# A change to a kernel

A Trainium2 kernel in raw Bass. Each change is traced through the code before it is run; then its result is given, and at the end why.

## The inputs

From the reference program:

~~~python
D_MODEL = 2048
BATCH = 1
SEQ = 512
DEPTH = 1
HEAD_DIM = 128
N_Q_HEADS = 8
N_KV_HEADS = 2
GQA_GROUP = N_Q_HEADS // N_KV_HEADS
ATTN_WIDTH = N_Q_HEADS * HEAD_DIM
KV_WIDTH = N_KV_HEADS * HEAD_DIM
WINDOW = 128
BLOCK = 128
N_BUCKETS = 32
MAX_DISTANCE = 128
HY_WIDTH = D_MODEL - ATTN_WIDTH
HY_ORDER = 2
SHORT_CONV = 3
POS_BANDS = 16
POS_EMB = 1 + 2 * POS_BANDS
FILTER_HIDDEN = 64
FAST_DECAY_PCT = 0.3
SLOW_DECAY_PCT = 1.5
DECAY_TARGET = 1e-2
MIX_WIDTH = ATTN_WIDTH + HY_WIDTH
IN_COLS = ATTN_WIDTH + 2 * KV_WIDTH + (HY_ORDER + 1) * HY_WIDTH
NORM_GROUP = 128
N_KEYS = 128
N_EXPERTS = N_KEYS * N_KEYS
PEER_HEADS = 8
PEER_QDIM = 256
PEER_QHALF = PEER_QDIM // 2
PEER_TOPK = 16
PEER_CHUNK = 128
NEG = -1e30
kernel_name = "hymba_swa_hyena_peer_deepnorm"
_drawn_inputs = setup_inputs
def setup_inputs(seed: int = 0) -> dict:
    key = jax.random.key(seed)
    ks = iter(jax.random.split(key, 40))
    beta = (8.0 * DEPTH) ** (-0.25)
    def nrm(shape, scale):
        return jax.random.normal(next(ks), shape, jnp.float32) * scale
    L = DEPTH
    return {
        "x": nrm((BATCH, SEQ, D_MODEL), 1.0),
        "ln0_g": 1.0 + nrm((D_MODEL,), 0.02),
        "ln0_b": nrm((D_MODEL,), 0.02),
        "rel_bias": nrm((N_BUCKETS, N_Q_HEADS), 0.5),
        "w_in": nrm((L, D_MODEL, IN_COLS), D_MODEL ** -0.5),
        "sink": nrm((L, N_Q_HEADS), 0.5),
        "conv_w": nrm((L, SHORT_CONV, (HY_ORDER + 1) * HY_WIDTH), 0.6),
        "conv_b": nrm((L, (HY_ORDER + 1) * HY_WIDTH), 0.02),
        "f_w1": nrm((L, POS_EMB, FILTER_HIDDEN), POS_EMB ** -0.5),
        "f_b1": nrm((L, FILTER_HIDDEN), 0.1),
        "f_freq1": 1.0 + nrm((L, FILTER_HIDDEN), 0.1),
        "f_w2": nrm((L, FILTER_HIDDEN, FILTER_HIDDEN), FILTER_HIDDEN ** -0.5),
        "f_b2": nrm((L, FILTER_HIDDEN), 0.1),
        "f_freq2": 1.0 + nrm((L, FILTER_HIDDEN), 0.1),
        "f_w3": nrm((L, FILTER_HIDDEN, HY_ORDER * 2 * HY_WIDTH), FILTER_HIDDEN ** -0.5),
        "hy_bias": nrm((L, HY_ORDER, HY_WIDTH), 0.1),
        "mix_norm_g": 1.0 + nrm((L, MIX_WIDTH), 0.02),
        "w_out": nrm((L, MIX_WIDTH, D_MODEL), beta * MIX_WIDTH ** -0.5),
        "ln1_g": 1.0 + nrm((L, D_MODEL), 0.02),
        "ln1_b": nrm((L, D_MODEL), 0.02),
        "peer_wq": nrm((L, D_MODEL, PEER_HEADS * PEER_QDIM), D_MODEL ** -0.5),
        "peer_subkeys": nrm((L, 2, N_KEYS, PEER_QHALF), PEER_QHALF ** -0.5),
        "peer_u": nrm((L, N_EXPERTS, D_MODEL), D_MODEL ** -0.5),
        "peer_v": nrm((L, N_EXPERTS, D_MODEL), beta),
        "ln2_g": 1.0 + nrm((L, D_MODEL), 0.02),
        "ln2_b": nrm((L, D_MODEL), 0.02),
    }
def setup_inputs(seed=0):
    import zlib
    import numpy as np
    out = dict(_drawn_inputs(seed))
    spreads = {}
    factors = {'sink': 64.0, 'ln2_g': 8.071, 'ln2_b': 7.757}
    for name, (base, spread) in spreads.items():
        noise = np.random.default_rng([zlib.crc32(name.encode()), seed]).standard_normal(out[name].shape)
        drawn = base * np.exp(spread * noise) if base else spread * noise
        out[name] = __import__('jax').numpy.asarray(drawn.astype(out[name].dtype))
    for name, factor in factors.items():
        out[name] = (out[name] * factor).astype(out[name].dtype)
    return out
~~~

## The kernel

This version passes the check below. Parts that the changes do not touch are left out, as marked.

~~~python
import math
from contextlib import ExitStack
import numpy as np
import concourse.bass as bass
from concourse import mybir
F32 = mybir.dt.float32
F32R = mybir.dt.float32r
U32 = mybir.dt.uint32
ALU = mybir.AluOpType
ACT = mybir.ActivationFunctionType
AX_X = mybir.AxisListType.X
P = 128
D = 2048
T = 512
KC = D // P
TT = T // P
NQ, NKV = 8, 2
HY = 1024
HC = HY // P
IN_BLOCKS = NQ + 2 * NKV + 3 * HC
NFILT = 64
FB = 2 * T // P
PH, TOPK, NKEYS = 8, 16, 128
PAIRS = PH * TOPK
HALF = 1024
WB = 2 * HALF
RAW = 4
GROUPS = 32
GC = 4
GT = 64
# ... lines 31 to 37 left out
class Scope(ExitStack):
    def __init__(self, nc, at, prefix=""):
        super().__init__()
        self.prefix = prefix
        self.nc, self.at, self.base = nc, at, -(-nc.sbuf_base // 64) * 64
    def sb(self, name, shape, dt=F32):
        tile = self.nc.alloc_sbuf_tensor_at(self.prefix + name, shape, dt, offset=self.base + self.at)
        self.at += -(-4 * math.prod(shape[1:]) // 64) * 64
        assert self.base + self.at <= self.nc.sbuf_usable_end, name
# ... lines 47 to 49 left out
    def sem(self, name):
        sem = self.enter_context(self.nc.semaphore(self.prefix + name))
        self.callback(self.nc.sync.sem_clear, sem)
        return sem
def load_first_pieces(sp, raw, raw_landed, weights):
    for i in range(RAW):
        sp.dma_start(raw[:, i, :], weights[i // 2, :, i % 2, :]).then_inc(raw_landed[i], 16)
def split_product(pe, out, pairs, first, last):
    n = 3 * len(pairs)
    i = 0
    for s_hi, s_lo, m_hi, m_lo in pairs:
        for a, b in ((s_hi, m_hi), (s_hi, m_lo), (s_lo, m_hi)):
# ... lines 62 to 69 stand in the diff
        stats = s.sb(f"{name}_stats", [P, TT, 4, 6])
        minus_mean = s.sb(f"{name}_minus_mean", [P, TT])
        mv = s.sb(f"{name}_meanvar", [P, TT, 2])
        std = s.sb(f"{name}_std", [P, TT])
# ... lines 74 to 79 left out
        var_ready = s.sem(f"{name}_var_ready")
        std_ready = s.sem(f"{name}_std_ready")
        centred = s.sem(f"{name}_centred")
        y_ready = s.sem(f"{name}_y_ready")
# ... lines 84 to 90 stand in the diff
            sp.dma_start(gb[:, :], gain.partition_broadcast(P)).then_inc(params_landed, 16)
            sp.dma_start(bb[:, :], bias.partition_broadcast(P)).then_inc(params_landed, 16)
            if ahead is not None:
                load_first_pieces(sp, *ahead)
            if store is not None:
# ... lines 96 to 102 stand in the diff
            def link(ins):
                links[0] += 1
                ins.then_inc(chain, 1)
                dve.wait_ge(chain, links[0])
            dve.memset(eps[:, :], 1e-5).then_inc(eps_set, 1)
            def statistics(t):
                if x_landed is not None:
                    dve.wait_ge(x_landed[t], 16)
                for q in range(4):
                    ins = dve.bn_stats(stats[:, t, q, :], X[:, t, q * 512:(q + 1) * 512])
                link(ins)
                link(dve.bn_aggr(mv[:, t, :], stats[:, t, :, :]))
                dve.tensor_scalar(minus_mean[:, t:t + 1], mv[:, t, 0:1], -1.0, None, ALU.mult).then_inc(var_ready, 1)
            def normalise(t):
# ... lines 117 to 121 left out
                link(dve.scalar_tensor_tensor(X[:, t, :], X[:, t, :], rstd[:, t:t + 1], gb[:, :], ALU.mult, ALU.mult))
                dve.tensor_tensor(X[:, t, :], X[:, t, :], bb[:, :], ALU.add).then_inc(y_ready, 1)
            def low_parts(t):
                for q in range(4):
                    dve.wait_ge(hi_ready, 4 * t + q + 1)
                    hi = split[0][:, 4 * q:4 * q + 4, t * P:(t + 1) * P].bitcast(F32)
                    dve.tensor_tensor(split[1][:, 4 * q:4 * q + 4, t * P:(t + 1) * P],
# ... lines 129 to 131 left out
            for t in range(TT):
# ... lines 133 to 135 left out
                if split is not None and t >= 1:
                    low_parts(t - 1)
            if split is not None:
                low_parts(TT - 1)
        def high_parts(act, t):
            for q in range(4):
                act.wait_ge(bank_turned, 4 * t + q + 1)
                act.activation(split[0][:, 4 * q:4 * q + 4, t * P:(t + 1) * P],
                               turned[:, q, :].rearrange("p (k t) -> p k t", k=4), ACT.Copy).then_inc(hi_ready, 1)
            if alpha_after:
                act.activation(X[:, t, :], X[:, t, :], ACT.Copy, scale=ALPHA)
        @block.scalar
        def _(act):
            act.wait_ge(eps_set, 1)
            for t in range(TT):
                act.wait_ge(var_ready, t + 1)
                act.activation(std[:, t:t + 1], mv[:, t, 1:2], ACT.Sqrt, bias=eps[:, :]).then_inc(std_ready, 1)
                act.activation(X[:, t, :], X[:, t, :], ACT.Identity, bias=minus_mean[:, t:t + 1]).then_inc(centred, 1)
                if split is not None and t >= 1:
                    high_parts(act, t - 1)
            if split is not None:
                high_parts(act, TT - 1)
        if split is not None:
            @block.tensor
            def _(pe):
                for t in range(TT):
                    pe.wait_ge(y_ready, t + 1)
                    for q in range(4):
                        if t >= 1:
                            pe.wait_ge(lo_ready, 4 * (t - 1) + q + 1)
                        for k in range(4):
# ... lines 167 to 173 stand in the diff
        acc = s.ps(f"{name}_acc", [P, 2, 512])
        hi_ready = s.sem(f"{name}_hi_ready")
        lo_ready = s.sem(f"{name}_lo_ready")
        block_done = s.sem(f"{name}_block_done")
        bank_free = s.sem(f"{name}_bank_free")
        n_groups = n_blocks // 4
        block = s.enter_context(nc.Block())
        @block.sync
        def _(sp):
            def load(g, i):
                sp.dma_start(raw[:, i % RAW, :], weights[g * 4 + i // 2, :, i % 2, :]).then_inc(raw_landed[i % RAW], 16)
            with sp.Fori(0, n_groups - 1) as g:
                for i in range(8):
                    sp.wait_ge(lo_ready, g * 8 + (i + 1))
                    load(g, i + RAW)
            for i in range(8 - RAW):
                sp.wait_ge(lo_ready, (n_groups - 1) * 8 + i + 1)
                load(n_groups - 1, i + RAW)
        @block.scalar
        def _(act):
            def high(g, j):
                for i in (2 * j, 2 * j + 1):
                    act.wait_ge(raw_landed[i % RAW], g * 32 + 16 * (i // RAW + 1))
                    act.activation(w_hi[:, j % 2, (i % 2) * HALF:(i % 2 + 1) * HALF], raw[:, i % RAW, :],
# ... lines 198 to 201 left out
                    act.activation(out[:, g * 4 + j, :], acc[:, j % 2, :], ACT.Copy).then_inc(bank_free, 1)
                    if j + 2 < nexts:
                        high(g, j + 2)
# ... lines 205 to 210 stand in the diff
        @block.vector
        def _(dve):
            with dve.Fori(0, n_groups) as g:
                for i in range(8):
                    dve.wait_ge(hi_ready, g * 8 + (i + 1))
                    at = (i // 2) % 2, slice((i % 2) * HALF, (i % 2 + 1) * HALF)
                    dve.tensor_tensor(w_lo[:, at[0], at[1]], raw[:, i % RAW, :], w_hi[:, at[0], at[1]].bitcast(F32),
                                      ALU.subtract).then_inc(lo_ready, 1)
        @block.tensor
        def _(pe):
            with pe.Fori(0, n_groups) as g:
                for j in range(4):
                    pe.wait_ge(lo_ready, g * 8 + (2 * j + 2))
                    pe.wait_ge(bank_free, g * 4 + (j + 1))
                    pairs = [(w_hi[:, j % 2, k * P:(k + 1) * P], w_lo[:, j % 2, k * P:(k + 1) * P],
                              x_hi[:, k, :], x_lo[:, k, :]) for k in range(KC)]
                    split_product(pe, acc[:, j % 2, :], pairs, True, True).then_inc(block_done, 1)
def opening_stage(nc, at, x_landed, a, X0, ident, ones, hidden, bias):
    with Scope(nc, at) as s:
# ... lines 230 to 237 left out
        cols = s.sb("filter_cols", [NFILT, 4])
# ... lines 239 to 253 left out
        block = s.enter_context(nc.Block())
        @block.sync
        def _(sp):
# ... lines 257 to 262 left out
            for i, col in enumerate((a["f_b1"], a["f_freq1"], a["f_b2"], a["f_freq2"])):
                sp.dma_start(cols[:, i:i + 1], col).then_inc(landed, 16)
            sp.dma_start(ident[:, :], a["ident"]).then_inc(constants_landed, 16)
# ... lines 266 to 268 left out
            sp.dma_start(bias_rows, rows[:, :].unsqueeze(1).to_broadcast([NQ, P, 512])).then_inc(rows_out, 16)
            sp.wait_ge(rows_out, 16)
            sp.dma_start(bias[:, :, :], bass.AP(bias_rows.tensor, P - 1, [[511, P], [P * 512, NQ], [1, 384]])
# ... lines 272 to 275 left out
        def _(pe):
            pe.wait_ge(tables, 48)
            pe.matmul(rows_acc[0:NQ, :], rb[:, :], onehot[:, :], start=True, stop=True).then_inc(rows_ps, 1)
            pe.wait_ge(landed, 16 * 7)
            pe.matmul(acc[0:NFILT, 0, :], w1s[:, :], z[:, :], start=True, stop=True).then_inc(summed, 1)
            pe.wait_ge(sines, 1)
            pe.matmul(acc[0:NFILT, 1, :], w2s[:, :], hidden[:, :], start=True, stop=True).then_inc(summed, 1)
        @block.vector
        def _(dve):
            links = [0]
            def link(ins):
                links[0] += 1
                ins.then_inc(chain, 1)
# ... lines 289 to 293 left out
            for i in range(2):
                dve.wait_ge(summed, i + 1)
                link(dve.tensor_scalar(arg[:, :], acc[0:NFILT, i, :], cols[:, 2 * i:2 * i + 1],
                                       cols[:, 2 * i + 1:2 * i + 2], ALU.add, ALU.mult))
                link(dve.tensor_scalar(turns[:, :], arg[:, :], 0.5 / math.pi, ROUND_MAGIC, ALU.mult, ALU.add))
                link(dve.tensor_scalar(turns[:, :], turns[:, :], ROUND_MAGIC, None, ALU.subtract))
                link(dve.scalar_tensor_tensor(arg[:, :], turns[:, :], -TWO_PI_HI, arg[:, :], ALU.mult, ALU.add))
                link(dve.scalar_tensor_tensor(arg[:, :], turns[:, :], -TWO_PI_LO, arg[:, :], ALU.mult, ALU.add))
# ... lines 302 to 304 left out
        def _(act):
            for t in range(TT):
                act.dma_start(X0[:, t, :], a["x"][t * P:(t + 1) * P, :]).then_inc(x_landed[t], 16)
            for i in range(2):
                act.wait_ge(reduced, i + 1)
                act.activation(hidden[:, :], arg[:, :], ACT.Sin).then_inc(sines, 1)
def attention_stage(nc, at, low_at, proj, mixT, ident, bias, sink, v_tok, x1_tok, taps_dram, tap_bias_dram):
    first = NQ + 2 * NKV
    with Scope(nc, at) as s, Scope(nc, low_at) as s2:
# ... lines 314 to 348 left out
        block = s.enter_context(nc.Block())
        SCALE = 1.0 / math.sqrt(P)
        TILES = [(n, kb) for n in range(TT) for kb in range(max(0, n - 1), min(TT, n + 2))]
        KEYS = [(P, 384), (0, 384), (0, 384), (0, 256)]
        PLACE = [(0, 0), (1, 0), (2, 0), (0, 256)]
        def scores(n):
            bank, at = PLACE[n]
# ... lines 356 to 359 left out
        def _(sp):
            sp.dma_start(taps[:, :, :], taps_dram).then_inc(tables, 16)
            sp.dma_start(tap_bias[:, :], tap_bias_dram).then_inc(tables, 16)
            sp.dma_start(sink_sb[:, :], sink.partition_broadcast(P)).then_inc(tables, 16)
# ... lines 364 to 413 left out
        def _(dve):
            links = [0]
            def link(ins):
                links[0] += 1
                ins.then_inc(chain, 1)
                dve.wait_ge(chain, links[0])
            def side_taps(j):
                src, dst = proj[:, first + j, :], target(j)
                dve.wait_ge(centre, j + 1)
                dve.scalar_tensor_tensor(dst[:, 1:T], src[:, 0:T - 1], taps[:, j, 0:1], dst[:, 1:T],
                                         ALU.mult, ALU.add).then_inc(left, 1)
                dve.wait_ge(left, j + 1)
                dve.scalar_tensor_tensor(dst[:, 0:T - 1], src[:, 1:T], taps[:, j, 2:3], dst[:, 0:T - 1],
                                         ALU.mult, ALU.add).then_inc(done, 1)
# ... lines 428 to 435 left out
            for i in range(NQ + 1):
                if i < NQ:
# ... lines 438 to 446 left out
                    dve.tensor_scalar(nm[:, b, :], m[:, b, :], sink_sb[:, i:i + 1], -1.0, ALU.max,
                                      ALU.mult).then_inc(max_ready, 1)
# ... lines 449 to 461 left out
        def _(act):
            act.wait_ge(tables, 48)
            def centre_tap(j):
# ... lines 465 to 468 left out
                act.activation(target(j), proj[:, first + j, :], ACT.Identity, scale=taps[:, j, 1:2],
                               bias=tap_bias[:, j:j + 1]).then_inc(centre, 1)
# ... lines 471 to 477 left out
            for i in range(NQ + 2):
                if i < NQ:
# ... lines 480 to 488 left out
                    act.activation(es[:, b, :], nm[:, b, :], ACT.Exp, bias=sink_sb[:, i:i + 1]).then_inc(exps, 1)
# ... lines 490 to 504 left out
def long_conv_stage(nc, at, o, proj, z_tok, x1_tok, mixT, hidden, idft, dft_dram, idft_dram, decay_dram, w3_dram,
                    hy_bias_dram, ones):
    first = NQ + 2 * NKV
    with Scope(nc, at, f"order{o}_") as s:
# ... lines 509 to 539 left out
        block = s.enter_context(nc.Block())
        def cols(c):
# ... lines 542 to 547 left out
        def _(sp):
            sp.dma_start(w3, w3_dram[:, o * 2048:(o + 1) * 2048]).then_inc(first_landed, 16)
            sp.dma_start(decay, decay_dram).then_inc(first_landed, 16)
            sp.dma_start(bias_row[:, :], hy_bias_dram[o:o + 1, :]).then_inc(first_landed, 16)
            if o == 0:
                sp.dma_start(dft, dft_dram).then_inc(dft_landed, 16)
                sp.dma_start(idft[:, :, :], idft_dram).then_inc(idft_landed, 16)
# ... lines 555 to 620 left out
        def _(dve):
            links = [0]
            def link(ins):
                links[0] += 1
                ins.then_inc(chain, 1)
                dve.wait_ge(chain, links[0])
            dve.wait_ge(first_landed, 16 * 3)
            for i, (t, d, c) in enumerate(JOBS):
                dve.wait_ge(h_ready, i + 1)
                dst = taps_f if d == 0 else taps_b
                dve.tensor_tensor(dst[:, t, cols(c)], acc[:, i % 4, :], decay[:, t, cols(c)],
                                  ALU.mult).then_inc(h_decayed, 1)
# ... lines 633 to 661 left out
            for i in range(8):
                dve.wait_ge(t_ready, i + 1)
                if o == 0:
                    c, t = i // 4, i % 4
                    ins = dve.tensor_tensor(z_tok[:, t, cols(c)], acc[:, i % 4, :], x1_tok[:, t, cols(c)], ALU.mult)
                else:
                    ins = dve.tensor_tensor(mixT[:, 8 + i, :], acc[:, i % 4, :], proj[:, first + i, :], ALU.mult)
                ins.then_inc(t_read, 1)
        @block.gpsimd
        def _(pool):
            for i in range(8):
                c, j = i // 4, i % 4
                pool.wait_ge(k_read, i + 1)
                nc.gpsimd.tensor_tensor(product(j, c), product(j, c), work[:, 0, :], ALU.subtract)
                nc.gpsimd.tensor_tensor(product(4 + j, c), product(4 + j, c), work[:, 1, :],
                                        ALU.add).then_inc(y_ready, 1)
        @block.scalar
        def _(act):
            for i, (t, d, c) in enumerate(JOBS):
                act.wait_ge(h_decayed, i + 1)
                if i >= 2:
                    act.wait_ge(abs_used, i - 1)
                src = taps_f if d == 0 else taps_b
                act.activation(work[:, i % 2, :], src[:, t, cols(c)], ACT.Abs).then_inc(abs_ready, 1)
            for i in range(2 * FB):
                act.wait_ge(u_ready, i + 1)
                act.activation(usp[:, i // 2, cols(i % 2)], acc[:, i % 4, :], ACT.Copy).then_inc(u_kept, 1)
def group_norm_stage(nc, at, mixT, mix_hi, mix_lo, gain_dram, group_rows_dram, group_cols_dram, ahead):
    with Scope(nc, at) as s:
        gain = s.sb("group_gain", [P, KC])
# ... lines 692 to 708 left out
        block = s.enter_context(nc.Block())
        @block.sync
        def _(sp):
            sp.dma_start(gain[:, :], gain_dram).then_inc(landed, 16)
            sp.dma_start(group_rows[:, :, :], group_rows_dram).then_inc(landed, 16)
            sp.dma_start(group_cols[:, :, :], group_cols_dram).then_inc(landed, 16)
            load_first_pieces(sp, *ahead)
        @block.scalar
        def _(act):
            for i in range(KC):
                if i >= 4:
                    act.wait_ge(summed, i - 3)
                act.activation(sq[:, i % 4, :], mixT[:, i, :], ACT.Square).then_inc(squared, 1)
            act.wait_ge(summed, KC)
            act.wait_ge(inverted, 1)
            act.activation(rms[:, :], sums[0:KC, :], ACT.Sqrt, bias=eps[:, :], scale=1.0 / P).then_inc(rooted, 1)
            for i in range(KC):
                act.wait_ge(normed, i + 1)
                act.activation(mix_hi[:, i, :], scaled[:, i, :], ACT.Copy).then_inc(high, 1)
        @block.tensor
        def _(pe):
            pe.wait_ge(landed, 16 * 3)
            for i in range(KC):
                pe.wait_ge(squared, i + 1)
                pe.matmul(sums[0:KC, :], group_rows[:, i, :], sq[:, i % 4, :], start=i == 0,
                          stop=i == KC - 1).then_inc(summed, 1)
            pe.wait_ge(inverted, 2)
            for i in range(KC):
                if i >= 4:
                    pe.wait_ge(normed, i - 3)
                pe.matmul(back[:, i % 4, :], group_cols[:, i, :], rms[:, :], start=True, stop=True).then_inc(spread, 1)
        @block.vector
        def _(dve):
# ... lines 742 to 749 left out
            for i in range(KC + 2):
                if i < KC:
                    dve.wait_ge(spread, i + 1)
                    dve.tensor_tensor(scaled[:, i, :], scaled[:, i, :], back[:, i % 4, :], ALU.mult).then_inc(normed, 1)
# ... lines 754 to 757 left out
def output_stage(nc, at, raw, raw_landed, X, x_dram, weights, mix_hi, mix_lo):
    with Scope(nc, at) as s:
# ... lines 760 to 762 left out
        x_landed = s.sem("wo_x_landed")
# ... lines 764 to 768 left out
        block = s.enter_context(nc.Block())
        @block.sync
        def _(sp):
            def load(g, i):
                sp.dma_start(raw[:, i % RAW, :], weights[g * 4 + i // 2, :, i % 2, :]).then_inc(raw_landed[i % RAW], 16)
            with sp.Fori(0, SLICES - 1) as g:
                for i in range(8):
                    sp.wait_ge(lo_ready, g * 8 + (i + 1))
                    load(g, i + RAW)
            for i in range(8 - RAW):
                sp.wait_ge(lo_ready, (SLICES - 1) * 8 + i + 1)
                load(SLICES - 1, i + RAW)
        @block.scalar
        def _(act):
            def high(g, j):
                for i in (2 * j, 2 * j + 1):
                    act.wait_ge(raw_landed[i % RAW], g * 32 + 16 * (i // RAW + 1))
# ... lines 786 to 792 left out
            act.dma_start(X[:, :, :], x_dram.rearrange("(t p) d -> p t d", p=P)).then_inc(x_landed, 16)
# ... lines 794 to 798 left out
        def add(dve, g):
            dve.wait_ge(x_landed, 16)
# ... lines 801 to 806 left out
        def _(dve):
            def low(g, i):
                dve.wait_ge(hi_ready, g * 8 + (i + 1))
                at = (i // 2) % 2, slice((i % 2) * HALF, (i % 2 + 1) * HALF)
                dve.tensor_tensor(w_lo[:, at[0], at[1]], raw[:, i % RAW, :], w_hi[:, at[0], at[1]].bitcast(F32),
                                  ALU.subtract).then_inc(lo_ready, 1)
            for i in range(4):
                low(0, i)
            for g in range(SLICES):
                for i in range(4, 12 if g + 1 < SLICES else 8):
                    if i == 10:
                        add(dve, g)
                    low(g, i)
                if g + 1 == SLICES:
                    add(dve, g)
        @block.tensor
        def _(pe):
            for g in range(SLICES):
                for j in range(4):
                    pe.wait_ge(lo_ready, g * 8 + 2 * j + 2)
                    for t in range(TT):
                        if j == 0 and g >= 2:
                            pe.wait_ge(bank_free, 4 * (g - 2) + t + 1)
                        rows = slice(t * P, (t + 1) * P)
                        pairs = [(mix_hi[:, 4 * j + k, rows], mix_lo[:, 4 * j + k, rows],
                                  w_hi[:, j % 2, k * 512:(k + 1) * 512], w_lo[:, j % 2, k * 512:(k + 1) * 512])
                                 for k in range(4)]
                        mm = split_product(pe, acc[:, (g % 2) * 4 + t, :], pairs, j == 0, j == 3)
                    mm.then_inc(block_done, 1)
def routing_stage(nc, at, raw, raw_landed, weights, x_hi, x_lo, subkeys, iotas, ident, i1T, i2T, gT):
    with Scope(nc, at) as s:
# ... lines 838 to 842 left out
        S = s.sb("key_scores", [P, 4, TT, NKEYS])
# ... lines 844 to 872 left out
        block = s.enter_context(nc.Block())
        @block.sync
        def _(sp):
            def load(g, i):
                sp.dma_start(raw[:, i % RAW, :], weights[g * 4 + i // 2, :, i % 2, :]).then_inc(raw_landed[i % RAW], 16)
            sp.dma_start(keysT[:, :, :], subkeys.rearrange("s d k -> d s k")).then_inc(landed, 16)
            sp.dma_start(iota16[:, :], iotas[:, 0:TOPK]).then_inc(landed, 16)
            with sp.Fori(0, N - 1) as g:
                for i in range(8):
                    sp.wait_ge(lo_ready, g * 8 + (i + 1))
                    load(g, i + RAW)
            for i in range(8 - RAW):
                sp.wait_ge(lo_ready, (N - 1) * 8 + i + 1)
                load(N - 1, i + RAW)
        @block.tensor
        def _(pe):
# ... lines 889 to 907 left out
            for x in range(3):
                for t in range(TT):
                    mm = pe.transpose(turn_acc[:, x, t * P:(t + 1) * P], picks[:, x, t, :], ident[:, :])
                mm.then_inc(turned, 1)
        @block.scalar
        def _(act):
            def high(g, j):
                for i in (2 * j, 2 * j + 1):
                    act.wait_ge(raw_landed[i % RAW], g * 32 + 16 * (i // RAW + 1))
                    act.activation(w_hi[:, j % 2, (i % 2) * HALF:(i % 2 + 1) * HALF], raw[:, i % RAW, :],
# ... lines 918 to 932 left out
            act.sem_inc(q_ready, 2)
            act.sem_inc(kept, 2)
# ... lines 935 to 943 left out
        def _(pool):
            with pool.Fori(0, N) as g:
                for i in range(8):
                    pool.wait_ge(hi_ready, g * 8 + (i + 1))
                    at = (i // 2) % 2, slice((i % 2) * HALF, (i % 2 + 1) * HALF)
                    nc.gpsimd.tensor_tensor(w_lo[:, at[0], at[1]], raw[:, i % RAW, :],
                                            w_hi[:, at[0], at[1]].bitcast(F32), ALU.subtract).then_inc(lo_ready, 1)
        @block.vector
        def _(dve):
            links = [0]
            def link(ins):
                links[0] += 1
                ins.then_inc(chain, 1)
# ... lines 957 to 977 left out
            def pick(h):
                dve.tensor_copy(best_f[:, :, 2 * h:2 * h + 2, :], best_i[:, :, 2 * h:2 * h + 2, :])
                for t in range(TT):
                    last = dve.tensor_tensor(cand[:, t, :].rearrange("p (a b) -> p a b", a=TOPK),
                                             best[:, t, 2 * h, :].unsqueeze(2).to_broadcast([P, TOPK, TOPK]),
                                             best[:, t, 2 * h + 1, :].unsqueeze(1).to_broadcast([P, TOPK, TOPK]),
# ... lines 984 to 990 left out
                dve.tensor_tensor(top[:, h, :, :], top[:, h, :, :],
                                  total[:, h, :].unsqueeze(2).to_broadcast([P, TT, TOPK]),
                                  ALU.subtract).then_inc(shifted, 1)
                dve.wait_ge(shifted, h + 1)
                for side in range(2):
                    link(dve.tensor_tensor(same[:, :, :, :], part_f[:, side, :, :].unsqueeze(3).to_broadcast([P, TT, TOPK, TOPK]),
                                           iota16[:, :].unsqueeze(1).unsqueeze(1).to_broadcast([P, TT, TOPK, TOPK]),
                                           ALU.is_equal))
                    link(dve.tensor_tensor(same[:, :, :, :], same[:, :, :, :],
                                           best_f[:, :, 2 * h + side, :].unsqueeze(2).to_broadcast([P, TT, TOPK, TOPK]),
                                           ALU.mult))
                    link(dve.tensor_reduce(picks[:, side, :, h * TOPK:(h + 1) * TOPK], same[:, :, :, :], AX_X, ALU.add))
            dve.sem_inc(ranked, 4)
# ... lines 1004 to 1011 left out
            for h in range(PH):
                last = dve.tensor_tensor(picks[:, 2, :, h * TOPK:(h + 1) * TOPK], top[:, h, :, :],
                                         total[:, h, :].unsqueeze(2).to_broadcast([P, TT, TOPK]), ALU.mult)
            last.then_inc(picked, 1)
# ... lines 1016 to 1022 stand in the diff
        cols = s.sb("pick_cols", [P, 3, GT])
        hot = s.sb("onehots", [P, SLOTS, 2, 4, NKEYS])
        G = s.sb("gate_tile", [P, 2, NKEYS, GT])
        acc = s.ps("gate_acc", [P, 4, 4, NKEYS])
        landed = s.sem("iota_landed")
# ... lines 1028 to 1036 stand in the diff
        @block.sync
        def _(sp):
            sp.dma_start(iota[:, :], iotas).then_inc(landed, 16)
            load_first_pieces(sp, *ahead)
            with sp.Fori(0, TILES // 2) as g:
# ... lines 1042 to 1070 stand in the diff
                                       start=True, stop=True)
                    mm.then_inc(used, 1)
# ... lines 1073 to 1084 stand in the diff
                act.sem_inc(stored[b], 16)
            with act.Fori(0, TILES // 2) as g:
                for b in range(2):
                    weight(g, b, 0)
                    act.wait_ge(stored[b], g * 16 + 16)
                    for m in range(BANKS):
                        if m + 1 < BANKS:
                            weight(g, b, m + 1)
# ... lines 1093 to 1099 stand in the diff
        G = s.sb("peer_gates", [P, 2, T // GT, 2 * GT])
        act_f = s.sb("peer_gated", [P, 2, T])
        act_hi = s.sb("peer_gated_hi", [P, GC, T], F32R)
        act_lo = s.sb("peer_gated_lo", [P, GC, T], F32R)
# ... lines 1104 to 1106 left out
        hi_ready = s.sem("peer_hi_ready")
        lo_ready = s.sem("peer_lo_ready")
# ... lines 1109 to 1111 left out
        gated_hi = s.sem("peer_gated_hi_ready")
        gated_lo = s.sem("peer_gated_lo_ready")
        out_ready = s.sem("peer_out_ready")
        out_free = s.sem("peer_out_free")
        block = s.enter_context(nc.Block())
        LAST = GROUPS - 1
        @block.sync
        def _(sp):
            def load(g, i):
                q, half = i // 2 % 8, i % 2
                src = u_dram if q < GC else v_dram
                sp.dma_start(raw[:, i % RAW, :], src[(g + i // 16) * GC + q % GC, :, half, :]
                             ).then_inc(raw_landed[i % RAW], 16)
            with sp.Fori(0, LAST) as g:
                for i in range(16):
                    sp.wait_ge(lo_ready, g * 16 + (i + 1))
                    load(g, i + RAW)
            for i in range(16 - RAW):
                sp.wait_ge(lo_ready, LAST * 16 + i + 1)
                load(LAST, i + RAW)
        @block.gpsimd
        def _(pool):
# ... lines 1134 to 1139 stand in the diff
                for k in range(2):
                    pool.wait_ge(gated, g * GC + (2 * k + 2 + 2))
                    load(g + 1, k)
        @block.scalar
        def _(act):
            def high(g, q):
                for i in (2 * q, 2 * q + 1):
                    act.wait_ge(raw_landed[i % RAW], g * 64 + 16 * (i // RAW + 1))
                    act.activation(w_hi[:, q % GC, (i % 2) * HALF:(i % 2 + 1) * HALF], raw[:, i % RAW, :],
                                   ACT.Copy).then_inc(hi_ready, 1)
            def steps(g, more):
# ... lines 1151 to 1153 left out
                    high(g, GC + j)
                if more:
                    for j in range(GC):
                        act.wait_ge(out_ready, g * 16 + (4 * j + 4))
                        high(g + 1, j)
            for j in range(GC):
                high(0, j)
            with act.Fori(0, LAST) as g:
                steps(g, True)
            steps(LAST, False)
        @block.vector
        def _(dve):
            def low(g, q):
                for i in (2 * q, 2 * q + 1):
                    dve.wait_ge(hi_ready, g * 16 + (i + 1))
                    part = slice((i % 2) * HALF, (i % 2 + 1) * HALF)
                    dve.tensor_tensor(w_lo[:, q % GC, part], raw[:, i % RAW, :], w_hi[:, q % GC, part].bitcast(F32),
                                      ALU.subtract).then_inc(lo_ready, 1)
            def steps(g, more):
                for j in range(GC):
# ... lines 1174 to 1176 left out
                    dve.tensor_tensor(act_f[:, j % 2, :].rearrange("p (n t) -> p n t", t=GT),
                                      pre[:, j % 2, :].rearrange("p (n t) -> p n t", t=GT),
                                      G[:, j // 2, :, (j % 2) * GT:(j % 2 + 1) * GT], ALU.mult).then_inc(gated, 1)
# ... lines 1180 to 1185 left out
                for j in range(GC):
                    for t in range(TT):
                        dve.wait_ge(out_ready, g * 16 + (4 * j + t + 1))
                        x = X[:, t, j * 512:(j + 1) * 512]
                        dve.tensor_tensor(x, x, acc[:, t, :], ALU.add).then_inc(out_free, 1)
                    if more:
                        low(g + 1, j)
            dve.sem_inc(gated, 2)
            dve.sem_inc(out_free, 4)
            for j in range(GC):
                low(0, j)
            with dve.Fori(0, LAST) as g:
                steps(g, True)
            steps(LAST, False)
        @block.tensor
        def _(pe):
            with pe.Fori(0, GROUPS) as g:
                for j in range(GC):
                    pe.wait_ge(lo_ready, g * 16 + (2 * j + 2))
                    pe.wait_ge(gated, g * GC + (j + 1))
                    pairs = [(w_hi[:, j, k * P:(k + 1) * P], w_lo[:, j, k * P:(k + 1) * P], x_hi[:, k, :],
                              x_lo[:, k, :]) for k in range(KC)]
# ... lines 1208 to 1224 left out
KB = 1024
def build(nc, a):
    W_AT = 137 * KB
    with Scope(nc, 0) as s:
        ident = s.sb("ident", [P, P])
        ones = s.sb("ones", [P, P])
# ... lines 1231 to 1236 stand in the diff
    with Scope(nc, 189 * KB) as s:
        raw = s.sb("raw_weights", [P, RAW, HALF])
        hidden = s.sb("filter_hidden", [NFILT, T])
# ... lines 1240 to 1249 stand in the diff
        x1_tok = s.sb("x1_tok", [P, TT, HY])
    attention_stage(nc, W_AT, 189 * KB, proj, mixT, ident, bias, a["sink"], z_tok, x1_tok, a["conv_w"], a["conv_b"])
    with Scope(nc, W_AT) as s:
        idft = s.sb("idft", [P, FB, T])
    for o in range(2):
        long_conv_stage(nc, W_AT + 16 * KB, o, proj, z_tok, x1_tok, mixT, hidden, idft, a["dft"], a["idft"], a["decay"],
                        a["f_w3"], a["hy_bias"], ones)
    with Scope(nc, 65 * KB) as s:
        mix_hi = s.sb("mix_hi", [P, KC, T], F32R)
        mix_lo = s.sb("mix_lo", [P, KC, T], F32R)
    with Scope(nc, 1 * KB) as s:
        X = s.sb("residual", [P, TT, D])
        h_hi = s.sb("h1T_hi", [P, KC, T], F32R)
        h_lo = s.sb("h1T_lo", [P, KC, T], F32R)
        i1T = s.sb("i1T", [P, T])
        i2T = s.sb("i2T", [P, T])
        gT = s.sb("gT", [P, T])
    with Scope(nc, 0, "w_out_") as s:
        raw_landed = [s.sem(f"landed{i}") for i in range(RAW)]
        group_norm_stage(nc, W_AT, mixT, mix_hi, mix_lo, a["mix_g"], a["group_rows"], a["group_cols"],
                         ahead=(raw, raw_landed, a["w_out"]))
        output_stage(nc, W_AT, raw, raw_landed, X, a["h0_dram"], a["w_out"], mix_hi, mix_lo)
    with Scope(nc, 0, "peer_wq_") as s:
        raw_landed = [s.sem(f"landed{i}") for i in range(RAW)]
        norm_stage(nc, W_AT, "norm1", X, a["ln1_g"], a["ln1_b"], split=(h_hi, h_lo), ident=ident, alpha_after=True,
                   ahead=(raw, raw_landed, a["peer_wq"]))
        routing_stage(nc, 103 * KB, raw, raw_landed, a["peer_wq"], h_hi, h_lo, a["subkeysT"], a["iota"], ident, i1T, i2T,
# ... lines 1277 to 1286 stand in the diff
    large = 8 + (np.log(np.maximum(n, 1).astype(np.float32) / np.float32(8)) / np.float32(math.log(16.0))
                 * np.float32(8)).astype(np.int32)
    return np.where(rel > 0, nb, 0) + np.where(n < 8, n, np.minimum(large, nb - 1))
def constants():
    c = {"ident": np.eye(P), "ones": np.ones((P, P)), "iota": np.tile(np.arange(P), (P, 1))}
# ... lines 1292 to 1319 left out
def layouts(i):
# ... lines 1321 to 1325 left out
    u = i["peer_u"][0].reshape(NKEYS, P, KC, P).transpose(0, 3, 2, 1).reshape(NKEYS, P, 2, HALF)
    a = {
        "x": i["x"][0], "ln0_g": i["ln0_g"], "ln0_b": i["ln0_b"], "rel_bias": i["rel_bias"],
        "w_in": by_columns(i["w_in"][0]), "sink": i["sink"][0],
# ... lines 1330 to 1337 left out
        "subkeysT": i["peer_subkeys"][0].transpose(0, 2, 1), "peer_u": u,
        "peer_v": by_slices(i["peer_v"][0]).reshape(-1, P, 2, HALF),
        "ln2_g": i["ln2_g"][0], "ln2_b": i["ln2_b"][0],
    }
    return {k: np.ascontiguousarray(v) for k, v in a.items()}
def kernel(**inputs):
# ... lines 1344 to 1350 left out
    a["h0_dram"] = nc.dram_tensor("h0_dram", (T, D), F32).ap()
    a["bias_rows"] = nc.dram_tensor("bias_rows", (NQ, P, 512), F32).ap()
    a["g_dram"] = nc.dram_tensor("g_dram", (T // GT, P, NKEYS // 2, 2 * GT), F32).ap()
# ... lines 1354 to 1356 left out
~~~

## The check

Each version is built for the chip and then run in the instruction-level simulator with its race detector on. The run must end, and the outputs must be finite and agree with the reference within bounds. A version can fail by a data race, a semaphore race, a deadlock, NaN or inf, wrong values, a read of memory that it has not written, or a refusal by the build. The simulator fills memory that was never written with NaN and refuses most reads of bytes that still belong to an earlier tile. The race detector takes semaphore waits and drains, with what follows from them, as order. Queue order serves between TensorE's matmuls and transposes, except in the row-tile case below; on another engine it does not order a compute instruction's write after an earlier compute instruction's read, whatever the distance. It also counts as data races, when nothing orders them, two engines on one PSUM bank and 32-partition quadrant, reads included; two matmuls from different row tiles of one tiling mode into one bank and quadrant; and two Pool instructions in which different Q7 cores both read or both write the same 16 partitions, the cores being counted from each operand's start partition. A wait on an engine's compute instruction covers its earlier compute instructions. Most reads of SBUF or PSUM bytes last written under another tensor's name are refused, padding included.

## Change 1, to the kernel above

~~~diff
--- before.py
+++ after.py
@@ -62,8 +62,8 @@
             mm = pe.matmul(out, a, b, start=first and i == 0, stop=last and i == n - 1)
             i += 1
     return mm
-def norm_stage(nc, at, name, X, gain, bias, x_landed=None, split=None, ident=None, store=None, alpha_after=False,
-               ahead=None):
+def norm_stage(nc, at, name, X, gain, bias, x_landed=None, split=None, ident=None, store=None, stored=None,
+               alpha_after=False, ahead=None):
     with Scope(nc, at) as s:
         gb = s.sb(f"{name}_gain", [P, D])
         bb = s.sb(f"{name}_bias", [P, D])
@@ -84,7 +84,6 @@
         bank_turned = s.sem(f"{name}_bank_turned")
         hi_ready = s.sem(f"{name}_hi_ready")
         lo_ready = s.sem(f"{name}_lo_ready")
-        stored = s.sem(f"{name}_stored")
         block = s.enter_context(nc.Block())
         @block.sync
         def _(sp):
@@ -96,7 +95,6 @@
                 for t in range(TT):
                     sp.wait_ge(y_ready, t + 1)
                     sp.dma_start(store[t * P:(t + 1) * P, :], X[:, t, :]).then_inc(stored, 16)
-                sp.wait_ge(stored, 16 * TT)
         @block.vector
         def _(dve):
             links = [0]
@@ -167,7 +165,7 @@
                             c = 4 * q + k
                             mm = pe.transpose(turned[:, q, k * P:(k + 1) * P], X[:, t, c * P:(c + 1) * P], ident[:, :])
                         mm.then_inc(bank_turned, 1)
-def projection_stage(nc, at, name, raw, raw_landed, weights, n_blocks, x_hi, x_lo, out):
+def projection_stage(nc, at, name, raw, raw_landed, place_free, weights, n_blocks, x_hi, x_lo, out):
     with Scope(nc, at) as s:
         w_hi = s.sb(f"{name}_w_hi", [P, 2, WB], F32R)
         w_lo = s.sb(f"{name}_w_lo", [P, 2, WB], F32R)
@@ -205,6 +203,7 @@
             act.sem_inc(bank_free, 2)
             high(0, 0)
             high(0, 1)
+            act.wait_ge(place_free, 16 * TT)
             with act.Fori(0, n_groups - 1) as g:
                 steps(g, 6)
             steps(n_groups - 1, 4)
@@ -1016,7 +1015,7 @@
             for x, dst in enumerate((i1T, i2T, gT)):
                 dve.wait_ge(turned, x + 1)
                 dve.tensor_copy(dst[:, :], turn_acc[:, x, :])
-def gate_stage(nc, at, i1T, i2T, gT, iotas, g_dram, ahead):
+def gate_stage(nc, at, i1T, i2T, gT, iotas, g_dram, stored, ahead):
     with Scope(nc, at) as s:
         SLOTS = 4
         iota = s.sb("iota128", [P, NKEYS])
@@ -1028,9 +1027,9 @@
         cols_ready = s.sem("pick_cols_ready")
         hot_ready = s.sem("onehots_ready")
         weighted = s.sem("onehots_weighted")
+        fourth_ready = s.sem("fourth_banks_ready")
         used = s.sem("bank_multiplied")
         bank_kept = s.sem("gate_banks_kept")
-        stored = [s.sem(f"gates_stored{i}") for i in range(2)]
         TILES = T // GT
         BANKS = GT // 4
         block = s.enter_context(nc.Block())
@@ -1042,29 +1041,38 @@
                 for b in range(2):
                     sp.wait_ge(bank_kept, g * (2 * BANKS) + ((b + 1) * BANKS + 4))
                     sp.dma_start(g_dram[g * 2 + b], G[:, b, :, :].rearrange("p a b -> p (a b)")).then_inc(stored[b], 16)
-            for b in range(2):
-                sp.wait_ge(stored[b], 16 * TILES // 2 + 16)
         @block.vector
         def _(dve):
             dve.wait_ge(landed, 16)
             with dve.Fori(0, TILES) as g:
-                dve.wait_ge(hot_ready, g * BANKS + 1)
-                dve.wait_ge(weighted, g * BANKS + 1)
+                dve.wait_ge(fourth_ready, g * (BANKS // 4) + 1)
+                dve.wait_ge(weighted, g * (3 * BANKS // 4) + 1)
                 for x, src in enumerate((i1T, i2T, gT)):
                     dve.tensor_copy(cols[:, x, :], src[:, bass.ds(g * GT, GT)]).then_inc(cols_ready, 1)
                 dve.wait_ge(cols_ready, g * 3 + 3)
                 for m in range(BANKS):
                     dve.wait_ge(used, g * BANKS + (m + 1))
-                    dve.tensor_tensor(hot[:, m % SLOTS, :, :, :],
-                                      iota[:, :].unsqueeze(1).unsqueeze(1).to_broadcast([P, 2, 4, NKEYS]),
-                                      cols[:, 0:2, 4 * m:4 * m + 4].unsqueeze(3).to_broadcast([P, 2, 4, NKEYS]),
-                                      ALU.is_equal).then_inc(hot_ready, 1)
+                    sides = 1 if m % 4 == 3 else 2
+                    ins = dve.tensor_tensor(hot[:, m % SLOTS, 0:sides, :, :],
+                                            iota[:, :].unsqueeze(1).unsqueeze(1).to_broadcast([P, sides, 4, NKEYS]),
+                                            cols[:, 0:sides, 4 * m:4 * m + 4].unsqueeze(3).to_broadcast([P, sides, 4, NKEYS]),
+                                            ALU.is_equal)
+                    if sides == 2:
+                        ins.then_inc(hot_ready, 1)
+                    else:
+                        for i in range(4 * m, 4 * m + 4):
+                            ins = dve.tensor_scalar(hot[:, m % SLOTS, 1, i % 4, :], iota[:, :], cols[:, 1, i:i + 1],
+                                                    cols[:, 2, i:i + 1], ALU.is_equal, ALU.mult)
+                        ins.then_inc(fourth_ready, 1)
         @block.tensor
         def _(pe):
             pe.sem_inc(used, SLOTS)
             with pe.Fori(0, TILES) as g:
                 for m in range(BANKS):
-                    pe.wait_ge(weighted, g * BANKS + (m + 2))
+                    if m % 4 == 3:
+                        pe.wait_ge(fourth_ready, g * (BANKS // 4) + (m // 4 + 2))
+                    else:
+                        pe.wait_ge(weighted, g * (3 * BANKS // 4) + (m // 4 * 3 + m % 4 + 2))
                     pe.wait_ge(bank_kept, g * BANKS + (m + 1))
                     for i in range(4):
                         mm = pe.matmul(acc[:, m % 4, i, :], hot[:, m % SLOTS, 1, i, :], hot[:, m % SLOTS, 0, i, :],
@@ -1073,12 +1081,14 @@
         @block.scalar
         def _(act):
             def weight(g, b, m):
-                act.wait_ge(hot_ready, g * (2 * BANKS) + (b * BANKS + m + 1 + 1))
+                if m % 4 == 3:
+                    return
+                act.wait_ge(hot_ready, g * (3 * BANKS // 2) + (b * 3 * BANKS // 4 + m // 4 * 3 + m % 4 + 1))
                 for i in range(4):
                     part = hot[:, m % SLOTS, 1, i, :]
                     ins = act.activation(part, part, ACT.Copy, scale=cols[:, 2, 4 * m + i:4 * m + i + 1])
                 ins.then_inc(weighted, 1)
-            act.sem_inc(hot_ready, 1)
+            act.sem_inc(fourth_ready, 1)
             act.sem_inc(weighted, 1)
             act.sem_inc(bank_kept, 4)
             for b in range(2):
@@ -1093,7 +1103,7 @@
                         act.wait_ge(used, g * (2 * BANKS) + (b * BANKS + m + 1 + SLOTS))
                         act.activation(G[:, b, :, 4 * m:4 * m + 4], acc[:, m % 4, :, :].rearrange("p t k -> p k t"),
                                        ACT.Copy).then_inc(bank_kept, 1)
-def peer_stage(nc, at, raw, raw_landed, X, x_hi, x_lo, u_dram, v_dram, g_dram):
+def peer_stage(nc, at, raw, raw_landed, gates_stored, X, x_hi, x_lo, u_dram, v_dram, g_dram):
     with Scope(nc, at) as s:
         w_hi = s.sb("peer_w_hi", [P, GC, WB], F32R)
         w_lo = s.sb("peer_w_lo", [P, GC, WB], F32R)
@@ -1134,6 +1144,8 @@
             def load(g, k):
                 pool.dma_start(G[:, k, :, :], g_dram[:, :, g * 2 + k, :].rearrange("n p x -> p n x")
                                ).then_inc(g_landed[k], 16)
+            for b in range(2):
+                pool.wait_ge(gates_stored[b], 16 * (T // GT) // 2 + 16)
             for k in range(2):
                 load(0, k)
             with pool.Fori(0, LAST) as g:
@@ -1231,6 +1243,7 @@
         x_hi = s.sb("h0T_hi", [P, KC, T], F32R)
         x_lo = s.sb("h0T_lo", [P, KC, T], F32R)
         proj = s.sb("proj", [P, IN_BLOCKS, T])
+    with Scope(nc, 101 * KB) as s:
         X0 = s.sb("h0", [P, TT, D])
     with Scope(nc, 177 * KB) as s:
         bias = s.sb("bias", [P, NQ, 384])
@@ -1240,10 +1253,11 @@
     with Scope(nc, 0, "w_in_") as s:
         raw_landed = [s.sem(f"landed{i}") for i in range(RAW)]
         x_landed = [s.sem(f"x_landed{t}") for t in range(TT)]
+        h0_stored = s.sem("h0_stored")
         opening_stage(nc, 65 * KB, x_landed, a, X0, ident, ones, hidden, bias)
         norm_stage(nc, 65 * KB, "norm0", X0, a["ln0_g"], a["ln0_b"], x_landed=x_landed, split=(x_hi, x_lo), ident=ident,
-                   store=a["h0_dram"], ahead=(raw, raw_landed, a["w_in"]))
-        projection_stage(nc, W_AT, "proj_in", raw, raw_landed, a["w_in"], IN_BLOCKS, x_hi, x_lo, proj)
+                   store=a["h0_dram"], stored=h0_stored, ahead=(raw, raw_landed, a["w_in"]))
+        projection_stage(nc, W_AT, "proj_in", raw, raw_landed, h0_stored, a["w_in"], IN_BLOCKS, x_hi, x_lo, proj)
     with Scope(nc, 1 * KB) as s:
         mixT = s.sb("mixT", [P, KC, T])
         z_tok = s.sb("z_tok", [P, TT, HY])
@@ -1277,10 +1291,17 @@
                       gT)
     with Scope(nc, 0, "peer_u_") as s:
         raw_landed = [s.sem(f"landed{i}") for i in range(RAW)]
-        gate_stage(nc, 103 * KB, i1T, i2T, gT, a["iota"], a["g_dram"].rearrange("n p c x -> n p (c x)"),
+        gates_stored = [s.sem(f"gates_stored{i}") for i in range(2)]
+        gate_stage(nc, 103 * KB, i1T, i2T, gT, a["iota"], a["g_dram"].rearrange("n p c x -> n p (c x)"), gates_stored,
                    ahead=(raw, raw_landed, a["peer_u"]))
-        peer_stage(nc, 97 * KB, raw, raw_landed, X, h_hi, h_lo, a["peer_u"], a["peer_v"], a["g_dram"])
-    norm_stage(nc, W_AT, "norm2", X, a["ln2_g"], a["ln2_b"], store=a["out"])
+        peer_stage(nc, 97 * KB, raw, raw_landed, gates_stored, X, h_hi, h_lo, a["peer_u"], a["peer_v"], a["g_dram"])
+    with Scope(nc, 0, "out_") as s:
+        out_stored = s.sem("stored")
+        norm_stage(nc, W_AT, "norm2", X, a["ln2_g"], a["ln2_b"], store=a["out"], stored=out_stored)
+        with nc.Block() as block:
+            @block.sync
+            def _(sp):
+                sp.wait_ge(out_stored, 16 * TT)
 def t5_bucket(rel):
     nb = 16
     n = np.abs(rel)
~~~

### Trace

1. The diff, hunk by hunk.
 - `norm_stage` takes `stored` as a parameter, drops its own semaphore and drops the closing `sp.wait_ge(stored, 16 * TT)`.
 - `projection_stage` gains `place_free`, and ScalarE waits on it for 64 after `high(0, 1)`.
 - `gate_stage` takes `stored`, adds `fourth_ready`, and drops the two final `sp.wait_ge(stored[b], ...)`.
 - In `gate_stage`, every fourth bank is built and weighted on VectorE, and the PE, ACT and DVE counts on `hot_ready`, `weighted` and `fourth_ready` change.
 - `peer_stage` gets `gates_stored`; the Pool queue waits for it before `load(0, k)`.
 - `X0` moves to 101 KB. `h0_stored`, `gates_stored` and `out_stored` live in outer scopes, and a last block waits for `out_stored`.

2. Place of `X0`. It takes 4*2048*4 = 32 KB, so 101..133 KB. `proj` takes 36*512*4 = 72 KB. With `x_hi` and `x_lo` at 32 KB each and proj ending at `W_AT`, it spans 65..137 KB, so `h0` now lies inside it. `norm0` at 65 KB holds `gb` and `bb` (16 KB) plus small columns, ending well below 101 KB. The opening stage also starts at 65 KB; its printed tile `cols` is small and several others are left out, so its total cannot be formed.

3. Can the projection overwrite `h0` while its store is in flight? Four stores each add 16 to `h0_stored`. The first printed write into `out` is in `steps`, by ScalarE: `act.activation(out[:, g * 4 + j, :], ...)`. `act.wait_ge(place_free, 16 * TT)` asks for 64, the full total, before any `steps`. What runs earlier is `high(0, 0)` and `high(0, 1)`, writing `w_hi` at 137..153 KB, while `w_lo` sits at 153..169 KB. Neither touches 101..133 KB. The full count means all data has landed, so this closes. `h0_dram` is read much later, after that same wait.

4. Can the wait hang, or the clear race? The raw pieces and the stores were issued in the norm block on SP and need nothing from ACT's projection loop. `h0_stored` is cleared at the exit of `w_in_`, after the projection block in which 64 was observed. Closed.

5. Gate counts, with BANKS = 16, TILES = 4 and SLOTS = 4.
 - `weighted` starts at 1 and gains 12 per tile. PE at g=0, m=0 asks 2; m=2 asks 4; m=4 asks 0+3+0+2 = 5; m=14 asks 9+2+2 = 13. At g=3, m=14 it asks 49 = 1+48.
 - `fourth_ready` starts at 1 and gains 4 per tile. m=3 asks 2, m=15 asks 5, and at g=3 m=15 asks 17.
 - `hot_ready` has no initial increment now. ACT at g=0, b=0, m=0 asks 1; m=4 asks 4; m=14 asks 12; b=1, m=0 asks 13; g=1 asks 25.
 All agree with the producers.

6. Can `cols` be rewritten early? At tile g, DVE waits `fourth_ready` 4g+1 and `weighted` 12g+1. At g=1 these are 5 and 13: bank 15's last `tensor_scalar` and ACT's weighting of bank 14 are both complete. ACT reads `cols[:, 2, ...]` only in `weight`, and bank 15 is skipped there. Closed.

7. Is bank m%4==3 fully written before the PE reads? `tensor_tensor` fills side 0 (`0:1`), and four `tensor_scalar` fill side 1, i%4 = 0..3. The increment sits on the last, which covers the earlier ones. Slot reuse is held by `used` >= 16g+m+1 with 4 initial. The two pointer scalars are both columns of `cols`, one dtype. Legal and ordered.

8. What went with the removed final wait in `gate_stage`? `stored[b]` holds 16 from ACT, plus 16 per store, four stores each: 80 at the end. ACT's last wait is at g=3: `g * 16 + 16` = 64, which covers only the stores of g=0,1,2. The stores of `G[:, 0]` and `G[:, 1]` at g=3 are therefore unconfirmed when the block ends. The only remaining wait for 80 is `pool.wait_ge(gates_stored[b], ...)`.

9. Which bytes do those two stores read? From 103 KB = 105472: `iota` 512, `cols` 768, `hot` 4*2*4*128*4 = 16384, so `G` starts at 123136. Each half is 128*64*4 = 32768: `G[:, 0]` is 123136..155904 and `G[:, 1]` is 155904..188672.

10. Which bytes does `peer_stage` write first? From 97 KB = 99328: `w_hi` is 32768, to 132096; `w_lo` runs to 164864; the peer `G` to 173056. `w_lo[:, 0]` is 132096..140288, inside gate `G[:, 0]`. `w_lo[:, 3]` is 156672..164864, inside gate `G[:, 1]`. `w_hi[:, 3]` is 123904..132096, inside `G[:, 0]`.

11. Does anything order those writes after the stores? ACT's `high(0, q)` waits only `raw_landed`; its first pieces were loaded ahead, before the gate stores were issued. DVE's `low(0, 0)` waits only `hi_ready` 1, then writes `w_lo[:, 0, 0:1024]`. Its earlier `dve.sem_inc` calls wait for nothing. Pool's wait gates only its own loads into the peer `G`, and these reach DVE through later gating, after `low(0, j)`.
 Could the end of the block cover the stores? `load_first_pieces` is issued in one block and awaited by `raw_landed` in the next, so block ends are not used as DMA completion. The Trainium skill's DMA page says the order a kernel author has is the completion semaphore at its full increment. No such wait lies on ACT or DVE here.

12. Final norm: the stores read `X` under `out_stored`; the next block waits 64 before the scope's clear. Closed.

13. Weighing: steps 2 to 7 and 12 show no fault in what is printed. Steps 8 to 11 leave the last gate stores reading 123136..188672 while DVE rewrites part of that range with no semaphore path between them. That is unordered on every schedule, so the race detector is expected to report it, ahead of any spoiled value. A deadlock or count error is not expected.

Verdict before the run: it fails with a data race (chance of passing: 6 in 100).

### Result

The version failed with a data race.

~~~text
RaceCondition: Single-core race (core 0)
WRITE(peer_w_lo_6612) without proper synchronization with prior op READ(gate_tile_5935) that updates peer_u_gates_stored0 to 80, but this WRITE only waited on peer_u_gates_stored0 >= 64. The prior op is SDMA packets on HWDGE queue of SP (qSPDynamicHW) engines 0,1,2,3,4,5,6,7,8,9,10,11,12,13,14,15 (#185 on engine 0).
Prior Instruction I-5960 :  SP DMACopy out=[dt.float32@g_dram_set:R[SP_tmp_5958][[8192, 128], [1, 8192]], R64[SP_bcreg1_lo:SP_bcreg1_hi]] in=[dt.float32@gate_tile_5935_set:[[16384, 128], [1, 8192]], R64[SP_bcreg1_lo:SP_bcreg1_hi]] queue=qSPDynamicHW mode=Copy oob_is_err=True cce_op=AluOpType.bypass single_packet=False ant_dge_precooked=True  update:S[peer_u_gates_stored0]+=16
Current Instruction I-6948 : DVE TensorTensor wait:S[peer_hi_ready]>=1 out=[dt.float32r@peer_w_lo_6612_set:[[8192, 128], [1, 1024]]] in=[dt.float32@raw_weights_56_set:[[4096, 128], [1, 1024]], dt.float32@peer_w_hi_6611_set:[[8192, 128], [1, 1024]]] op=AluOpType.subtract  update:S[peer_lo_ready]++1
~~~

## Trying a fix

Steps 8 to 11 found this. DVE I-6948, `low(0, 0)`'s write of `w_lo`, waited only `peer_hi_ready` 1 and inherited `gates_stored0` 64; SP's I-5960 raises it to 80. ACT's `high(0, 2)` and `high(0, 3)` also write into gate `G[:, 0]`, so the patch takes it that both engines need 80 on both semaphores.

~~~diff
--- before.py
+++ after.py
@@ -1170,4 +1170,7 @@
                         high(g + 1, j)
             for j in range(GC):
+                if j == 2:
+                    for b in range(2):
+                        act.wait_ge(gates_stored[b], 16 * (T // GT) // 2 + 16)
                 high(0, j)
             with act.Fori(0, LAST) as g:
@@ -1205,4 +1208,6 @@
             dve.sem_inc(gated, 2)
             dve.sem_inc(out_free, 4)
+            for b in range(2):
+                dve.wait_ge(gates_stored[b], 16 * (T // GT) // 2 + 16)
             for j in range(GC):
                 low(0, j)
~~~

Each semaphore ends at 16 + 4 * 16 = 80, so the waits are met without help from the peer block. ACT's first two weight blocks end at 115712, below gate `G` at 123136; every later ACT write and every DVE write follows full completion. No space or existing count changes. The remaining risk is a later fault that this race hid, perhaps through left-out lines or the final norm. Chance of passing: 90 in 100.

The patched version passed the check.

The run confirms that the added waits order the writes after the gate stores; the patched version was not run on a chip. It adds more order than needed. "both engines need 80 on both semaphores" is too wide for ACT: `w_hi` ends at 132096, below `G[:, 1]` at 155904. `act_hi`, at 177152..185344, does lie in `G[:, 1]`; its write stands in left-out lines, so its order after DVE's waits, through `gated`, would have to be checked before ACT's second wait was dropped. DVE's writes reach `G[:, 1]` only from `low(0, 2)`, so its two waits could be split. No run tested either hunk alone.

## Why change 1 failed

The deciding rule, in the Trainium skill's DMA page and in the message, is that a count short of the full completion count does not show that a DMA has finished. Before the change SP waited for that count on both semaphores before the gate block ended, so every engine entered the peer block after the stores. A chip could store overwritten gates to DRAM; not run.

The trace in hindsight. The verdict before the run was right. Step 8 decided it by finding the missing last store in ScalarE's count; steps 9 to 11 gave the overlap and the missing path.

Step 5 is false in "TILES = 4": `T // GT` is 512 / 64 = 8. Its g=3 values are a middle trip; at g=7 the PE asks 97 = 1+96 for m=14 and 33 = 1+32 for m=15, so the counts still agree.

Step 10 leaves out `w_hi[:, 2]`, whose last 768 bytes lie in `G[:, 0]`, and `w_lo[:, 1]` and `w_lo[:, 2]`, which also overlap. The doubt in step 11 about block ends is settled by the message. Step 2 left the opening stage's total open on left-out lines; the patched version keeps that layout and passes.

To carry over. When a final DMA wait moves from the end of one block to one engine's queue in the next, list every access by any engine or DMA, that engine's own ahead of the wait included, that writes the DMA's source or reads or writes its destination, and check that each has a path, direct or through another engine, from the full completion count.
